# A change to a kernel

A Trainium2 kernel in Tile for eight cores. Each change is traced through the code before it is run; then its result is given, and at the end why.

## The inputs

From the reference program:

~~~python
D_MODEL = 1024
BATCH = 1
SEQ = 512
DEPTH = 1
CHUNK = 64
Q_BLOCK = 128
N_MEM = 256
HEAD_DIM = 64
A_HEADS = 4
A_QK_DIM = HEAD_DIM
A_V_DIM = 2 * HEAD_DIM
B_HEADS = 8
B_DIM = HEAD_DIM
B_LEFT_CHUNKS = 8
B_BAND = B_LEFT_CHUNKS + 1
REL_CLIP = 128
C_HEADS = 4
C_DIM = 128
D_FF = 2816
ROPE_THETA = 10000.0
EPS = 1e-6
NEG = -1e30
N_BRANCH = 3
A_Q = A_HEADS * 2 * A_QK_DIM
A_V = A_HEADS * A_V_DIM
B_W = B_HEADS * B_DIM
C_W = C_HEADS * C_DIM
BRANCH_W = 512
IN_COLS = 2 * A_Q + A_V + 3 * B_W + C_W
kernel_name = "hybrid_streaming_diff_chunk_mem_layer"
_first_inputs = setup_float32
_narrow_inputs = setup_float32
~~~

The reference program's inputs, by name, type and shape, before any split over the cores:

~~~text
x: bfloat16 [1, 512, 1024]
mem: bfloat16 [1, 256, 1024]
ffn1_norm: bfloat16 [1, 1024]
ffn1_wg: bfloat16 [1, 1024, 2816]
ffn1_wu: bfloat16 [1, 1024, 2816]
ffn1_wd: bfloat16 [1, 2816, 1024]
mix_norm: bfloat16 [1, 1024]
w_in: bfloat16 [1, 1024, 3584]
a_q_norm: bfloat16 [1, 64]
a_k_norm: bfloat16 [1, 64]
a_lambda: bfloat16 [1, 4, 64]
a_sub_norm: bfloat16 [1, 128]
b_q_norm: bfloat16 [1, 64]
b_k_norm: bfloat16 [1, 64]
b_rel_bias: bfloat16 [1, 8, 257]
mem_norm: bfloat16 [1, 1024]
w_mem_kv: bfloat16 [1, 1024, 1024]
c_q_norm: bfloat16 [1, 128]
c_k_norm: bfloat16 [1, 128]
w_gate: bfloat16 [1, 1024, 3072]
b_gate: bfloat16 [1, 3072]
w_branch: bfloat16 [1, 3, 512, 1024]
w_out: bfloat16 [1, 1024, 1024]
ffn2_norm: bfloat16 [1, 1024]
ffn2_wg: bfloat16 [1, 1024, 2816]
ffn2_wu: bfloat16 [1, 1024, 2816]
ffn2_wd: bfloat16 [1, 2816, 1024]
final_norm: bfloat16 [1, 1024]
~~~

## The kernel

This version passes the check below. Parts that the changes do not touch are left out, as marked.

~~~python
import numpy as np
import concourse.bass as bass
from concourse import mybir
BF = mybir.dt.bfloat16
F32 = mybir.dt.float32
F16 = mybir.dt.float16
ALU = mybir.AluOpType
AF = mybir.ActivationFunctionType
X = mybir.AxisListType.X
ALL8 = ("core_a", "core_b", "hbm")
GROUPS = [list(range(8))]
EPS = 1e-6
NEG = -1e30
FT = [(0, 128), (128, 128), (256, 96)]
def input_shard_spec():
    col = (None, None, ALL8)
    return {
        "ffn1_wg": col, "ffn1_wu": col, "ffn1_wd": (None, ALL8, None),
        "ffn2_wg": col, "ffn2_wu": col, "ffn2_wd": (None, ALL8, None),
        "w_mem_kv": col, "w_gate": col, "b_gate": (None, ALL8),
    }
def _np_bf16():
    import ml_dtypes
    return ml_dtypes.bfloat16
def _rope_tables():
    half = 32
    inv = 10000.0 ** (-np.arange(half, dtype=np.float32) / half)
    ang = np.arange(512, dtype=np.float32)[:, None] * inv[None, :].astype(np.float32)
    cos, sin = np.cos(ang), np.sin(ang)
    c = np.concatenate([cos, cos], 1).reshape(4, 128, 64).transpose(1, 0, 2)
    s = np.concatenate([-sin, sin], 1).reshape(4, 128, 64).transpose(1, 0, 2)
    return np.ascontiguousarray(np.stack([c, s], 1)).astype(np.float32)
PRIO = {}
class Ev:
    n = 0
    def __init__(self, t=None):
        self.t = t
        self.id = Ev.n
        Ev.n += 1
class Thread:
    def __init__(self, t, gen, prio, name):
        self.t, self.gen, self.prio, self.name = t, gen, prio, name
        self.wait, self.hint, self.pe, self.kids, self.rec = None, None, 0.0, 0, []
class Plan:
    HOP = 0.16
    def __init__(self):
        self.free = dict(V=0.0, S=0.0, T=0.0, P=0.0, D=1.2)
        self.threads, self.all = [], []
        self.cur = None
        n = dict(mm=4, tr=4, sm=3, prob=4, probT=3, silu=4, h1024=2, ktok=2, own32=3, obT=1, oaT=1, yT=1)
        self.slots = {k: [(0.0, i) for i in range(v)] for k, v in n.items()}
        self.got, self.held = [], {}
        self.waiting = []
        self.quiet = False
        self.log = []
        self.dur = None
        self.filler, self.share = None, 0.65
    def spawn(self, gen, prio=0.0, name=None):
        t = 0.0
        if self.cur:
            t = self.now()
            name = "%s.%d" % (self.cur.name, self.cur.kids)
            prio = self.cur.prio
            self.cur.kids += 1
            self.cur.rec.append(("s", name))
        th = Thread(t, gen, PRIO.get(name, prio), name)
        self.threads.append(th)
        self.all.append(th)
    def now(self):
        return max(self.cur.t, self.cur.pe)
    def run(self):
        while self.threads:
            best = None
            for th in self.threads:
                if th.wait is not None:
                    if any(e.t is None for e in th.wait):
                        continue
                    th.t = max([th.t, th.pe] + [e.t for e in th.wait])
                    th.pe = 0.0
                    th.wait = None
                s = th.t if th.hint == "T" else max(th.t, th.pe)
                if th.hint == "E":
                    s = max(s, min(self.free["S"], self.free["V"]))
                elif th.hint:
                    s = max(s, self.free[th.hint])
                k = (s - 0.06 * th.prio, -th.prio)
                if best is None or k < best[0]:
                    best = (k, th)
            assert best is not None, "threads wait on each other"
            th = self.cur = best[1]
            try:
                th.hint, w = next(th.gen)
                th.wait = None if w is None else (w if isinstance(w, (list, tuple)) else [w])
                if not (th.rec and th.rec[-1][0] == "a" and th.rec[-1][2] is False):
                    th.rec.append(("y", th.hint, [(e.id, e.const) if hasattr(e, "const") else (e.id, None) for e in th.wait or []]))
            except StopIteration:
                self.threads.remove(th)
        self.cur = None
    def acq(self, tag, n=1):
        rec = self.cur.rec
        rec.append(("a", tag, False, n))
        while len(self.slots[tag]) < n:
            e = Ev()
            self.waiting.append((tag, e))
            yield (self.cur.hint, e)
        rec[-1] = ("a", tag, True, n)
        for _ in range(n):
            self.slots[tag].sort()
            t, b = self.slots[tag].pop(0)
            self.cur.t = max(self.cur.t, t)
            if tag in ("mm", "tr", "sm"):
                self.got.append(b)
                self.held.setdefault((id(self.cur), tag), []).append(b)
    def hand_over(self, tag):
        return self.held[id(self.cur), tag].pop(0)
    def rel(self, tag, b=None):
        self.cur.rec.append(("r", tag))
        if b is None:
            b = self.held[id(self.cur), tag].pop(0) if tag in ("mm", "tr", "sm") else 0
        self.slots[tag].append((self.now(), b))
        for w in [w for w in self.waiting if w[0] == tag]:
            self.waiting.remove(w)
            w[1].t = self.now()
    def fill(self, gap):
        if self.filler and gap > 0.45:
            n = int((gap - 0.2) * (0.85 / 0.213 if self.free["T"] < 10 else self.share / 0.1313))
            for _ in range(n):
                self.filler()
    def done(self, ev, dt=0.0):
        self.cur.rec.append(("d", ev.id, dt))
        ev.t = self.now() + dt
    def mark(self):
        self.cur.rec.append(("m",))
        return self.now()
    def goto(self, t, k, dt=0.0):
        self.cur.rec.append(("g", k, dt))
        self.cur.t, self.cur.pe = t + dt, 0.0
def _free(ap_):
    n = 1
    for d in ap_.shape[1:]:
        n *= d
    return n
class Eng:
    def __init__(self, plan, name, eng):
        self.plan, self.name, self.eng = plan, name, eng
    def __getattr__(self, fn):
        f = getattr(self.eng, fn)
        def call(out, *a, **k):
# ... lines 149 to 186 left out
            return r
        return call
def kernel(tc, ins, outs):
    nc = tc.nc
    with (
        tc.sbuf_pool(name="wts", bufs=1) as wp,
        tc.sbuf_pool(name="act", bufs=1) as ap,
        tc.sbuf_pool(name="wrk", bufs=2) as wk,
        tc.psum_pool(name="psum", bufs=1) as pp,
    ):
        _body(tc, nc, ins, outs, wp, ap, wk, pp)
def _body(tc, nc, ins, outs, wp, ap, wk, pp):
    bf16 = _np_bf16()
    out = outs[0]
    plan = Plan()
    V, S, P, T = (Eng(plan, n, e) for n, e in zip("VSPT", (nc.vector, nc.scalar, nc.gpsimd, nc.tensor)))
    bank_mm = [pp.tile([128, 512], F32, name="bank_mm%d" % b) for b in range(4)]
    bank_tr = [pp.tile([128, 8, 128], F16, name="bank_tr%d" % b) for b in range(2)]
    bank_sm = [pp.tile([128, 512], F32, name="bank_sm%d" % b) for b in range(2)]
    def ps_mm(name):
        return bank_mm[plan.got.pop(0)]
    def ps_tr(name):
        b = plan.got.pop(0)
        return bank_tr[b // 2][:, 4 * (b % 2):4 * (b % 2) + 4]
    def ps_sm(name):
        b = plan.got.pop(0)
        return bank_sm[b // 2][:, 256 * (b % 2):256 * (b % 2) + 256]
    zeros = wp.tile([128, 256], BF, name="zeros")
    nc.vector.memset(zeros[:], 0.0)
    def filler():
        nc.tensor.matmul(bank_sm[1][:, 256:512], zeros[:, 0:128], zeros[:], start=False, stop=False, skip_group_check=True)
    nc.tensor.matmul(bank_sm[1][:, 256:512], zeros[:, 0:128], zeros[:], start=True, stop=False, skip_group_check=True)
    plan.filler = filler
    def stat(name, n=1):
        return wk.tile([128, n], F32, name=name, tag="st%d" % n, bufs=28 if n == 1 else 12)
    eye = np.eye(128, dtype=np.float32)
    same = (np.arange(128)[:, None] % 32 == np.arange(128)[None, :] % 32).astype(np.float32)
# ... lines 224 to 234 left out
    pid = nc.sync.partition_id()
    dma = nc.sync.dma_start
    xin = ins["x"][0].rearrange("(t p) d -> p t d", p=128)
    x_sb = ap.tile([128, 4, 1024], BF, name="x_sb", tag="b8_0")
    id16 = wp.tile([128, 128], F16, name="id16")
    crow = wp.tile([1, 3, 128], BF, name="crow")
    prow = ap.tile([1, 2944], BF, name="prow", tag="b8_3")
    PO = {}
    dma(x_sb[:, 0], xin[:, 0])
    dma(crow[:], c_rows[:])
    dma(prow[:, 0:1024], ins["ffn1_norm"][:])
    dma(x_sb[:, 1], xin[:, 1])
    dma(id16[:], c_f16[:])
    def ffn_tiles(pfx):
        wg = wp.tile([128, 8, 352], BF, name=pfx + "wg_sb", tag="wg")
        wu = wp.tile([128, 8, 352], BF, name=pfx + "wu_sb", tag="wu")
        wd = wp.tile([128, 3, 1024], BF, name=pfx + "wd_sb", tag="wd")
        sg = ins[pfx + "wg"][0].rearrange("(k p) f -> p k f", p=128)
        su = ins[pfx + "wu"][0].rearrange("(k p) f -> p k f", p=128)
        sd = ins[pfx + "wd"][0]
        def up():
            return [d for w, src in ((wg, sg), (wu, su)) for k in (0, 4) for d in (dma(w[:, k:k + 4], src[:, k:k + 4]),)]
        def down():
            return [dma(wd[:, 0:2], sd[0:256].rearrange("(k p) d -> p k d", p=128)),
                    dma(wd[0:96, 2], sd[256:352])]
        return wg, wu, wd, up, down
    wg1, wu1, wd1, up1, down1 = ffn_tiles("ffn1_")
    up1()
    for t in range(2, 4):
        dma(x_sb[:, t], xin[:, t])
    down1()
    off = 1024
    for nm, n in [("mem_norm", 1024), ("a_q_norm", 64), ("a_k_norm", 64), ("b_q_norm", 64), ("b_k_norm", 64),
                  ("c_q_norm", 128), ("c_k_norm", 128), ("a_sub_norm", 128)]:
        nc.gpsimd.dma_start(prow[:, off:off + n], ins[nm][:])
        PO[nm] = off
        off += n
    nc.gpsimd.dma_start(prow[:, off:off + 256], ins["a_lambda"].rearrange("o a b -> o (a b)"))
    idb = wp.tile([128, 2, 128], BF, name="idb")
    nc.gpsimd.dma_start(idb[:], c_bf[:])
    cf32 = wp.tile([128, 128], F32, name="cf32")
    nc.gpsimd.dma_start(cf32[:], c_f32[:])
    cgrp = wp.tile([4, 128], BF, name="cgrp")
    nc.gpsimd.dma_start(cgrp[:], c_grp[:])
    g3 = wp.tile([4, 3, 256], BF, name="g3")
    for i, nm in enumerate(["mix_norm", "ffn2_norm", "final_norm"]):
        nc.gpsimd.dma_start(g3[:, i], ins[nm][0].rearrange("(g c) -> g c", g=4))
    bgate = wp.tile([1, 384], BF, name="bgate")
    nc.gpsimd.dma_start(bgate[:], ins["b_gate"][:])
    rope = ap.tile([128, 2, 4, 64], F32, name="rope", tag="b4_4")
    nc.gpsimd.dma_start(rope[:], c_rope[:])
    mem_sb = ap.tile([128, 2, 1024], BF, name="mem_sb", tag="b4_2")
    dma(mem_sb[:], ins["mem"][0].rearrange("(t p) d -> p t d", p=128))
    brow = wp.tile([1, 257], BF, name="brow")
    dma(brow[:], ins["b_rel_bias"][0][bass.ds(pid, 1)])
    xres = ap.tile([128, 2, 256], BF, name="xres")
    xg = ins["x"][0].rearrange("(h t r) (g c) -> t g r h c", h=2, t=2, g=4)
    for t in range(2):
        for g in range(4):
            q = 32 * g + 16 * t
            dma(xres[q:q + 16], xg[t, g, bass.ds(pid * 16, 16)])
    wmem = wp.tile([128, 8, 128], BF, name="wmem")
    dma(wmem[:], ins["w_mem_kv"][0].rearrange("(k p) c -> p k c", p=128))
    win = wp.tile([128, 8, 448], BF, name="win")
    wsrc = ins["w_in"][0].rearrange("(k p) c -> p k c", p=128)
    pair = (pid >> 1) * 128
    for dst, src, n in [(0, pid * 64, 64), (64, pid * 64 + 512, 64), (128, pid * 64 + 1536, 64),
                        (192, pid * 64 + 2048, 64), (256, pair + 1024, 128), (384, pid * 64 + 2560, 64)]:
        dma(win[:, :, dst:dst + n], wsrc[:, :, bass.ds(src, n)])
    wgt = wp.tile([128, 8, 384], BF, name="wgt")
    dma(wgt[:], ins["w_gate"][0].rearrange("(k p) c -> p k c", p=128))
    wcq = wp.tile([128, 8, 512], BF, name="wcq")
    dma(wcq[:], wsrc[:, :, 3072:3584])
    wbr = ins["w_branch"][0]
    wbB = wp.tile([128, 4, 1024], BF, name="wbB")
    def hold(d, after):
        tc.add_manual_dep(d.ins, after.ins.name,
                          mybir.DependencyInfo(mybir.DependencyClass.Sync, mybir.DependencyReason.DATA), reason="load order")
    I32 = mybir.dt.int32
    def rsq(x, nm, n=1):
# ... lines 315 to 318 left out
        for it in range(2):
# ... lines 320 to 329 left out
            yield (None, None)
        return y
    def rsq_eps(ss, eps, nm, n=1):
        x = stat(nm + "x", n)
        V.tensor_scalar_add(x[:], ss, eps)
        yield ('V', None)
        return (yield from rsq(x[:], nm, n))
    def evac(dst, src):
        n = _free(dst)
        half = dst.dtype in (F16, BF) and src.dtype in (F16, BF)
        ds, dv = round(0.06 + 0.00083 * n, 4), round(0.07 + 0.0005 * n if half else 0.1 + 0.00104 * n, 4)
        plan.cur.rec.append(("e", ds, dv))
        on_s = plan.free["S"] + ds <= plan.free["V"] + dv
        plan.quiet, plan.dur = True, ds if on_s else dv
        r = S.copy(dst, src) if on_s else V.tensor_copy(dst, src)
        plan.quiet, plan.dur = False, None
        return r
# ... lines 347 to 360 left out
    def at(t):
        e = Ev(t)
        e.const = t
        return e
    epsb = wp.tile([128, 1], F32, name="epsb")
    V.memset(epsb[:], EPS)
    eps256 = wp.tile([1, 1], F32, name="eps256")
    V.memset(eps256[:], 256 * EPS)
    one32 = wp.tile([1, 128], F32, name="one32")
    V.memset(one32[:], 1.0)
    tiny = wp.tile([1, 1], F32, name="tiny")
    gx = wp.tile([128, 1024], BF, name="gx", tag="g1024")
    hT1 = [ap.tile([128, 8, 256], F16, name="hT1_%d" % H, tag="b4_%d" % H) for H in range(2)]
    hmT = ap.tile([128, 8, 256], F16, name="hmT", tag="b4_3")
    e_hT = [Ev() for _ in range(4)]
# ... lines 376 to 378 left out
    def bcast_row(dst, o, n):
        for c in range(0, n, 256):
            w = min(256, n - c)
            yield from plan.acq("sm")
            pb = ps_sm("pb")
            T.matmul(pb[:, 0:w], crow[:, 2], prow[:, o + c:o + c + w], start=True, stop=True)
            evac(dst[:, c:c + w], pb[:, 0:w])
            plan.rel("sm")
            yield (None, None)
    def t_gx():
        yield ('T', at(2.9))
        plan.free["T"] = 3.1
        for c0 in (0, 512):
            yield from plan.acq("mm")
            pb = ps_mm("pb")
            T.matmul(pb[:], crow[:, 2], prow[:, c0:c0 + 512], start=True, stop=True)
            V.tensor_copy(gx[:, c0:c0 + 512], pb[:])
            plan.rel("mm")
        plan.done(e_gx)
    def t_norm(src, gain, e_gain, dst_T, cols, nm, first, t0, ev):
        yield ('S', at(t0))
        yield from plan.acq("h1024")
        h = wk.tile([128, 1024], F16, name=nm + "h", tag="h1024", bufs=2)
        sq = h[:].bitcast(BF)
        ss = stat(nm + "ss")
        if first:
            S.activation(sq, src, AF.Square, scale=1.0 / 32, accum_out=ss[:])
            sd = stat(nm + "sd")
            S.activation(sd[:], ss[:], AF.Sqrt, bias=epsb[:])
            n_sqrt[0] += 1
            if n_sqrt[0] == 4:
                S.activation(tiny[:], epsb[0:1], AF.Tanh)
                plan.done(e_sqrt)
            yield ('V', e_gain)
            r = stat(nm + "r")
            V.reciprocal(r[:], sd[:])
        else:
            yield ('S', [e_sqrt, e_gain])
            S.activation(sq, src, AF.Square, scale=0.5, accum_out=ss[:])
            yield ('V', None)
            r = yield from rsq_eps(ss[:], 256 * EPS, nm)
        yield ('V', None)
        V.scalar_tensor_tensor(h[:], src, r[:], gain, ALU.mult, ALU.mult)
        yield ('T', None)
        for k0 in (0, 4):
            yield from plan.acq("tr")
            pt = ps_tr(nm + "pt")
            for k in range(4):
                T.transpose(pt[:, k], h[:, (k0 + k) * 128:(k0 + k + 1) * 128], id16[:])
            evac(dst_T[:, k0:k0 + 4, cols], pt[:])
            plan.rel("tr")
            if k0 == 0:
                yield (None, None)
        plan.rel("h1024")
        plan.done(ev)
    def hid_chain(gu, f, fn, hi, lo, slot, nm, ev):
        yield from plan.acq("silu")
        th = wk.tile([128, 256], F32, name=nm + "th", tag="silu", bufs=4)
        S.activation(th[0:fn], gu[0:fn, 0:256], AF.Tanh, scale=0.5)
        yield ('V', None)
        V.scalar_tensor_tensor(th[0:fn], th[0:fn], 1.0, gu[0:fn, 0:256], ALU.add, ALU.mult)
        yield ('V', None)
        if lo is not None:
            V.tensor_mul(th[0:fn], th[0:fn], gu[0:fn, 256:512])
            plan.rel("mm", slot)
            yield ('S', None)
            S.copy(hi[0:fn, f], th[0:fn])
            yield ('V', None)
            V.tensor_sub(lo[0:fn, f], th[0:fn], hi[0:fn, f])
        else:
            v3 = lambda a: a.rearrange("p (r t a) -> p r t a", r=8, t=2)
            V.tensor_mul(hi[0:fn, f].rearrange("p (t r a) -> p r t a", r=8, t=2), v3(th[0:fn]), v3(gu[0:fn, 256:512]))
            plan.rel("mm", slot)
        plan.rel("silu")
        plan.done(ev)
    def t_ffn(H, rhs_of, e_in, wg, wu, wd, split, part, nm, e_part, e_mm):
        yield ('T', e_in)
        hi = wk.tile([128, 3, 256], BF, name=nm + "hi", tag="hidhi", bufs=2)
        lo = wk.tile([128, 3, 256], BF, name=nm + "lo", tag="hidlo", bufs=2) if split else None
        e_h = [Ev() for _ in range(3)]
        for f, (f0, fn) in enumerate(FT):
            yield from plan.acq("mm")
            gu = ps_mm(nm + "gu")
            for j, w in enumerate((wg, wu)):
                for k in range(8):
                    T.matmul(gu[0:fn, 256 * j:256 * j + 256], w[:, k, f0:f0 + fn], rhs_of(k),
                             start=(k == 0), stop=(k == 7))
                if j == 0:
                    yield ('T', None)
            plan.spawn(hid_chain(gu, f, fn, hi, lo, plan.hand_over("mm"), nm, e_h[f]))
            yield ('T', None)
        hs = (hi, lo) if split else (hi,)
        for t in range(2):
            yield from plan.acq("mm", 2)
            pds = [ps_mm(nm + "pd") for _ in range(2)]
            for fs in ((0, 1), (2,)):
                yield ('T', [e_h[f] for f in fs])
                for dh in range(2):
                    for f in fs:
                        fn = FT[f][1]
                        for hx in hs:
                            T.matmul(pds[dh][:], hx[0:fn, f, 128 * t:128 * t + 128], wd[0:fn, f, 512 * dh:512 * dh + 512],
                                     start=(f == 0 and hx is hi), stop=(f == 2 and hx is hs[-1]), skip_group_check=True)
                    if t == 1 and fs == (2,) and dh == 1:
                        plan.done(e_mm)
                    if fs == (2,):
                        plan.spawn(part_evac(part, t, dh, pds[dh], e_part[2 * t + dh], plan.hand_over("mm")))
                    yield (None, None)
    def part_evac(part, t, dh, pd, ev, slot):
        evac(part[:, 2 * dh:2 * dh + 2, t], pd[:].rearrange("p (h c) -> p h c", h=2))
        plan.rel("mm", slot)
        plan.done(ev)
        yield (None, None)
    part1 = [ap.tile([128, 4, 2, 256], F32, name="part1_%d" % H, tag="b8_1") for H in range(2)]
    P1 = [ap.tile([128, 8, 256], F32, name="P1_%d" % H, tag="b8_%d" % (2 + H)) for H in range(2)]
    e_part1 = [[Ev() for _ in range(4)] for _ in range(2)]
    e_P1 = [Ev(), Ev()]
    def t_ex1(H):
        yield ('P', e_part1[H])
        coll("x", [(P1[H][:], part1[H][:].rearrange("p h t c -> p (h t) c"), dict(rearrange="R (S a) q c -> S (q a) R c"), 1024, e_P1[H])])
    gown = wp.tile([128, 3, 256], BF, name="gown")
    gqc = wp.tile([128, 640], F32, name="gqc")
# ... lines 501 to 503 left out
    gmem = wp.tile([128, 1024], BF, name="gmem", tag="g1024")
    gtab = wp.tile([128, 2, 4, 2, 64], F32, name="gtab")
    nlam = wp.tile([128, 1], F32, name="nlam")
    skew = wp.tile([128, 512], BF, name="skew")
    e_par, e_gtab, e_gq, e_gown = Ev(), Ev(), Ev(), Ev()
    def t_params():
        yield ('T', at(13.5))
        yield from bcast_row(gqc[:, 0:640], PO["a_q_norm"], 640)
        V.tensor_scalar_mul(gq32[:, 0], gq32[:, 0], 0.125)
        V.tensor_scalar_mul(gq32[:, 2], gq32[:, 2], 0.125)
        V.tensor_scalar_mul(gsub, gsub, 0.8)
        plan.done(e_gq)
        yield ('T', at(15.0))
        for i in range(3):
            yield from plan.acq("sm")
            pb = ps_sm("pbg")
            T.matmul(pb[:, 0:256], cgrp[:], g3[:, i], start=True, stop=True)
            evac(gown[:, i], pb[:, 0:256])
            plan.rel("sm")
            yield ('S', None)
        plan.done(e_gown)
        erow = ap.tile([1, 640], BF, name="erow", tag="b4_5")
        S.copy(erow[:, 0:383], brow[:, 256:257].broadcast_to([1, 383]))
        V.tensor_copy(erow[:, 383:640], brow[:, ::-1])
        yield ('V', None)
        edram = nc.dram_tensor("edram", [640], BF)
        dma(edram[:].unsqueeze(0), erow[:])
        dma(skew[:], bass.AP(edram, 0, [[1, 128], [1, 512]]))
        lrow = ap.tile([1, 4, 64], F32, name="lrow", tag="b4_6")
        lp = prow[:, 2688:2944].rearrange("p (a b) -> p a b", a=4)
        V.tensor_mul(lrow[:, 0], lp[:, 0], lp[:, 1])
        V.tensor_mul(lrow[:, 1], lp[:, 2], lp[:, 3])
        yield ('V', None)
        lsum = wp.tile([1, 2], F32, name="lsum")
        V.tensor_reduce(lsum[:], lrow[:, 0:2], X, ALU.add)
        yield ('T', None)
        yield from plan.acq("sm")
        pl = ps_sm("pl")
        T.matmul(pl[:, 0:2], one32[:], lsum[:], start=True, stop=True)
        lexp = wp.tile([128, 2], F32, name="lexp")
        S.activation(lexp[:], pl[:, 0:2], AF.Exp)
        plan.rel("sm")
        yield ('V', None)
        V.tensor_sub(nlam[:], lexp[:, 1:2], lexp[:, 0:1])
        yield ('V', None)
        V.tensor_scalar_sub(nlam[:], nlam[:], 0.2)
        yield ('T', e_hT)
        yield from bcast_row(gmem[:, 0:1024], PO["mem_norm"], 1024)
        plan.done(e_gmem)
        yield ('V', at(32.0))
        V.memset(skew[64:128, 448:512], NEG)
        plan.done(e_par)
    def t_gtab():
        yield ('P', e_gq)
        for j in range(2):
            P.tensor_mul(gtab[:, 0, :, j], rope[:, 0], gq32[:, j].unsqueeze(1).broadcast_to([128, 4, 64]))
            for hf in range(2):
                P.tensor_mul(gtab[:, 1, :, j, 32 * hf:32 * hf + 32], rope[:, 1, :, 32 * hf:32 * hf + 32],
                             gq32[:, j, 32 - 32 * hf:64 - 32 * hf].unsqueeze(1).broadcast_to([128, 4, 32]))
        plan.done(e_gtab)
        yield (None, None)
    memS = ap.tile([128, 512], F16, name="memS")
    memR = ap.tile([128, 8, 512], F16, name="memR")
    e_memS, e_memR = [Ev(), Ev()], Ev()
    def t_memkv(m):
        yield ('T', [e_hm[m], e_gq, at(19.0)])
        yield from plan.acq("sm")
        pk = ps_sm("pk")
        for k in range(8):
            T.matmul(pk[:, 0:128], hmT[:, k, 128 * m:128 * m + 128], wmem[:, k], start=(k == 0), stop=(k == 7))
        sq = wk.tile([128, 128], F32, name="mksq", tag="sq128", bufs=2)
        ss = stat("mkss")
        S.activation(sq[:], pk[:, 0:128], AF.Square, scale=16 * 128 ** -0.5, accum_out=ss[:])
        S.copy(memS[:, 256 + 128 * m:384 + 128 * m], pk[:, 0:128])
        yield ('V', None)
        r = yield from rsq_eps(ss[:], 256 * EPS, "mk")
        yield from plan.acq("ktok")
        kt = wk.tile([128, 128], F16, name="ktok", tag="ktok", bufs=2)
        V.scalar_tensor_tensor(kt[:], pk[:, 0:128], r[:], gc[:, 1], ALU.mult, ALU.mult)
        plan.rel("sm")
        yield ('T', None)
        yield from plan.acq("tr")
        pkt = ps_tr("pkt")
        T.transpose(pkt[:, 0], kt[:], id16[:])
        plan.rel("ktok")
        evac(memS[:, 128 * m:128 * m + 128], pkt[:, 0])
        plan.rel("tr")
        plan.done(e_memS[m])
    def t_memx():
        yield ('P', e_memS + [e_hRl[0]])
        coll("m", [(memR[:], memS[:], dict(repeat="R p f -> S p R f"), 1024, e_memR)])
    def own_rstd(src, nm):
        sq = wk.tile([128, 256], F32, name=nm + "sq", tag="sqown", bufs=2)
# ... lines 597 to 607 left out
    x1 = [ap.tile([128, 256], F32, name="x1_%d" % H) for H in range(2)]
    hOwn = [[ap.tile([128, 8, 32], F16, name="hOwn%d_%d" % (l, H)) for l in range(2)] for H in range(2)]
    hR = [[ap.tile([128, 8, 8, 2, 16], F16, name="hR%d_%d" % (l, H), tag="b4_%d" % (8 + l)) for l in range(2)]
          for H in range(2)]
    hN = [ap.tile([128, 2, 8, 128], F16, name="hN_%d" % i, tag="b4_%d" % (4 + i)) for i in range(4)]
    e_x1, e_hOwn = [Ev(), Ev()], [Ev(), Ev()]
    e_hRh, e_hRl = [Ev(), Ev()], [Ev(), Ev()]
    e_hN = [[Ev(), Ev()] for _ in range(4)]
    last = {}
    def t_mix(H):
        nm = "mx%d" % H
        yield ('V', [e_P1[H], e_gown])
        yield from plan.acq("own32")
        sm = wk.tile([128, 256], F32, name=nm + "sum", tag="own32", bufs=3)
        for c in (0, 128):
            V.tensor_reduce(sm[:, c:c + 128], P1[H][:, :, c:c + 128].rearrange("p r c -> p c r"), X, ALU.add)
            yield ('V', None)
        last["x1", H] = V.scalar_tensor_tensor(x1[H][:], sm[:], 0.25, xres[:, H], ALU.mult, ALU.add)
        plan.rel("own32")
        yield ('S', None)
        plan.done(e_x1[H])
        r = yield from own_rstd(x1[H][:], nm)
        yield from plan.acq("own32")
        h = wk.tile([128, 256], F32, name=nm + "h", tag="own32", bufs=3)
        V.scalar_tensor_tensor(h[:], x1[H][:], r[:], gown[:, 0], ALU.mult, ALU.mult)
        yield ('S', None)
        hl = wk.tile([128, 2, 256], F16, name=nm + "hl", tag="ownhl", bufs=2)
        S.copy(hl[:, 0], h[:])
        yield ('V', None)
        t_now = plan.mark()
        V.tensor_sub(hl[:, 1], h[:], hl[:, 0])
        t_lo = plan.mark()
        plan.rel("own32")
        for i in range(2):
            plan.goto((t_now, t_lo)[i], (1, 0)[i])
            yield from plan.acq("tr")
            pt = ps_tr(nm + "pt")
            for b in range(2):
                T.transpose(pt[:, b], hl[:, i, 128 * b:128 * b + 128], id16[:])
            dst = hOwn[H][i][:].rearrange("p (g b) t -> p b g t", b=2)
            srcv = pt[:, 0:2].rearrange("p b (g t) -> p b g t", g=4)
            (V.tensor_copy if i else S.copy)(dst, srcv)
            plan.rel("tr")
        plan.done(e_hOwn[H])
        yield ('P', None)
        fl = "p r k t a -> p r (k t a)"
        coll("h", [(hR[H][l][:].rearrange(fl), hOwn[H][l][:].rearrange("p k t -> p (k t)"), dict(repeat="R p f -> S p R f"), 512,
               (e_hRh, e_hRl)[l][H]) for l in range(2)])
        for l in range(2):
            for t in range(2):
                plan.spawn(t_unpack(H, l, t))
    def t_unpack(H, l, t):
        yield ('V', (e_hRh, e_hRl)[l][H])
        last["unp", H, l, t] = V.tensor_copy(hN[2 * H + t][:, l].rearrange("p k (r a) -> p k r a", r=8),
                                             hR[H][l][:, :, :, t].rearrange("p r k a -> p k r a"))
        plan.done(e_hN[2 * H + t][l])
        yield (None, None)
    qkT = ap.tile([128, 4, 512], F16, name="qkT")
    vt = ap.tile([128, 4, 192], F16, name="vt")
    e_qk = [Ev() for _ in range(4)]
    def t_qkv(i):
        nm = "qkv%d" % i
        yield ('T', [e_hN[i][0], e_gtab])
        yield from plan.acq("mm")
        pq = ps_mm(nm)
        for k in range(8):
            T.matmul(pq[:, 0:448], hN[i][:, 0, k], win[:, k, :], start=(k == 0), stop=False, skip_group_check=True)
            if k == 3:
                yield ('T', None)
        yield ('T', e_hN[i][1])
        for k in range(8):
            T.matmul(pq[:, 0:128], hN[i][:, 1, k], win[:, k, 0:128], start=False, stop=(k == 7), skip_group_check=True)
        sq = wk.tile([128, 256], F32, name=nm + "sq", tag="sqown", bufs=2)
        S.activation(sq[:], pq[:, 0:256], AF.Square, scale=2.0)
        tq = plan.mark()
        S.copy(vt[:, i], pq[:, 256:448])
        plan.goto(tq, 0, -0.3)
        t1 = wk.tile([128, 2, 64], F32, name=nm + "t1", tag="rt1", bufs=2)
        t2 = wk.tile([128, 2, 64], F32, name=nm + "t2", tag="rt2", bufs=2)
        pv = pq[:, 0:128].rearrange("p (j c) -> p j c", j=2)
        V.tensor_mul(t1[:], pv, gtab[:, 0, i])
        sw = lambda a: a.rearrange("p j (h c) -> p j h c", h=2)
        V.tensor_mul(sw(t2[:]), sw(pv)[:, :, ::-1], sw(gtab[:, 1, i]))
        plan.goto(tq, 0)
# ... lines 692 to 699 left out
        tm = wk.tile([128, 4, 2, 64], F16, name=nm + "tm", tag="qktok", bufs=2)
# ... lines 701 to 706 left out
        V.scalar_tensor_tensor(tm[:, 3, 1], pq[:, 192:256], r[:, 3:4], gq32[:, 3], ALU.mult, ALU.mult)
        plan.goto(t2_, 0, -0.2)
        V.scalar_tensor_tensor(tm[:, 2, 0], t1[:, 1], r[:, 1:2], tm[:, 1, 0], ALU.mult, ALU.subtract)
        V.scalar_tensor_tensor(tm[:, 0, 1], t1[:, 0], r[:, 0:1], tm[:, 0, 0], ALU.mult, ALU.subtract)
        plan.rel("mm")
        yield ('S', None)
        S.copy(tm[:, 3, 0], tm[:, 2, 0])
        yield ('T', None)
        yield from plan.acq("tr")
        pt = ps_tr(nm + "pt")
        for j in range(4):
            T.transpose(pt[:, j], tm[:, j].rearrange("p a c -> p (a c)"), id16[:])
        evac(qkT[:, :, 128 * i:128 * i + 128], pt[:])
        plan.rel("tr")
        plan.done(e_qk[i])
    oS = [ap.tile([128, 8, 2, 2, 16], F16, name="oS_%d" % H) for H in range(2)]
    oR = [ap.tile([128, 8, 2, 32], F16, name="oR_%d" % H) for H in range(2)]
    for H in range(2):
        P.memset(oS[H][64:128, :, 1], 0.0)
    e_o = [[Ev() for _ in range(4)] for _ in range(2)]
    e_oR = [Ev(), Ev()]
    def softmax(ps, n, nm):
        negm = stat(nm + "m")
        V.tensor_reduce(negm[:], ps[:, 0:n], X, ALU.max, negate=True)
        yield ('S', None)
        yield from plan.acq("prob")
        p = wk.tile([128, 512], F16, name=nm + "p", tag="prob", bufs=4)
        l = stat(nm + "l")
        S.activation(p[:, 0:n], ps[:, 0:n], AF.Exp, bias=negm[:], accum_out=l[:])
        plan.rel("mm")
        yield ('V', None)
        rl = stat(nm + "rl")
# ... lines 739 to 741 left out
        yield (None, None)
        return p
    def t_attn(i, br):
        H, t = i // 2, i % 2
# ... lines 746 to 748 left out
        nm = "at%d%d" % (i, br)
        yield from plan.acq("mm")
        ps = ps_mm(nm)
        if br == 0:
            T.matmul(ps[:, 0:n], qkT[:, 0, qs], qkT[:, 1, 0:n], start=True, stop=False, skip_group_check=True)
            T.matmul(ps[:, 0:n], qkT[0:64, 0, qs], qkT[0:64, 2, 0:n], start=False, stop=False, skip_group_check=True)
            T.matmul(ps[:, n - 128:n], crow[:, 0], crow[:, 1], start=False, stop=True, skip_group_check=True)
        else:
            T.matmul(ps[:, 0:n], qkT[64:128, 2, qs], qkT[64:128, 3, 0:n], start=True, stop=False)
            T.matmul(ps[:, 0:n], idb[:, 1], skew[:, 512 - n:512], start=False, stop=True)
        yield ('V', None)
        p = yield from softmax(ps, n, nm)
        yield from plan.acq("tr")
        pt = ps_tr(nm + "pt")
        for j in range(i + 1):
            T.transpose(pt[:, j], p[:, 128 * j:128 * j + 128], id16[:])
        plan.rel("prob")
        yield from plan.acq("probT")
        pT = wk.tile([128, 4, 128], F16, name=nm + "pT", tag="probT", bufs=3)
        evac(pT[:, 0:i + 1], pt[:, 0:i + 1])
        plan.rel("tr")
        yield ('T', None)
        m = 64 if br else 128
        vs = slice(128, 192) if br else slice(0, 128)
        yield from plan.acq("sm")
        po = ps_sm(nm + "po")
        for j in range(i + 1):
            T.matmul(po[0:m, 0:128], vt[:, j, vs], pT[:, j], start=(j == 0), stop=(j == i))
        plan.rel("probT")
        evac(oS[H][0:m, :, br, t], po[0:m, 0:128].rearrange("p (s a) -> p s a", s=8))
        plan.rel("sm")
        plan.done(e_o[H][2 * t + br])
    def t_ox(H):
        yield ('P', e_o[H])
        coll("o", [(oR[H][:].rearrange("p r b t -> p r (b t)"), oS[H][:].rearrange("p s b t a -> p s (b t a)"),
               dict(rearrange="R p S f -> S p R f"), 128, e_oR[H])])
    gS = [ap.tile([128, 2, 384], F16, name="gS_%d" % H) for H in range(2)]
    gR = [nc.dram_tensor("gR_%d" % H, [32, 8, 384], F16) for H in range(2)]
    gO = [ap.tile([128, 3, 256], F16, name="gO_%d" % H) for H in range(2)]
# ... lines 788 to 790 left out
        H, t = i // 2, i % 2
# ... lines 792 to 803 left out
    def t_gx2(H):
        yield ('P', e_gS[H])
        coll("g", [(gR[H][:], gS[H][:], dict(rearrange="R (S a) t f -> S (t a) R f"), 192, e_gR[H])])
        for g in range(4):
            dma(gO[H][32 * g:32 * g + 32],
                gR[H][:].rearrange("p r f -> p (r f)").rearrange("p (n g c) -> p g n c", n=3, g=4)[:, g])
        plan.done(e_gO[H], 4.0)
    ocT = [ap.tile([128, 4, 32], F16, name="ocT_%d" % H) for H in range(2)]
    e_oc = [Ev(), Ev()]
    def t_cattn(H):
        nm = "ca%d" % H
        yield ('T', [e_hOwn[H], e_gq])
        yield from plan.acq("sm")
        pc = ps_sm(nm)
        for k in range(8):
            for g in range(4):
                T.matmul(pc[32 * g:32 * g + 32, 0:128], hOwn[H][0][:, k], wcq[:, k, 128 * g:128 * g + 128],
                         start=(k == 0), stop=(k == 7), skip_group_check=True)
        sq = wk.tile([128, 128], F32, name=nm + "sq", tag="sq128", bufs=2)
        ss = stat(nm + "ss")
        S.activation(sq[:], pc[:, 0:128], AF.Square, scale=16.0, accum_out=ss[:])
        yield ('V', None)
        r = yield from rsq_eps(ss[:], 256 * 128 * EPS, nm)
        yield from plan.acq("ktok")
        cq = wk.tile([128, 128], F16, name=nm + "cq", tag="ktok", bufs=2)
        V.scalar_tensor_tensor(cq[:], pc[:, 0:128], r[:], gc[:, 0], ALU.mult, ALU.mult)
        plan.rel("sm")
        yield ('T', None)
        yield from plan.acq("tr")
        pt = ps_tr(nm + "pt")
        T.transpose(pt[:, 0], cq[:], id16[:])
        cqT = wk.tile([128, 128], F16, name=nm + "cqT", tag="cqT", bufs=2)
        plan.rel("ktok")
        evac(cqT[:], pt[:, 0])
        plan.rel("tr")
        yield ('T', e_memR)
        yield from plan.acq("mm")
        ps = ps_mm(nm + "s")
        for g in range(4):
            T.matmul(ps[32 * g:32 * g + 32, 0:256], cqT[:, 32 * g:32 * g + 32], memR[:, g, 0:256],
                     start=True, stop=True, skip_group_check=True)
        yield ('V', None)
        p = yield from softmax(ps, 256, nm)
        yield from plan.acq("tr")
        pt2 = ps_tr(nm + "pt2")
        for m in range(2):
            T.transpose(pt2[:, m], p[:, 128 * m:128 * m + 128], id16[:])
        plan.rel("prob")
        yield from plan.acq("probT")
        pT = wk.tile([128, 4, 128], F16, name=nm + "pT", tag="probT", bufs=3)
        evac(pT[:, 0:2], pt2[:, 0:2])
        plan.rel("tr")
        yield ('T', None)
        yield from plan.acq("sm")
        po = ps_sm(nm + "po")
        for g in range(4):
            for m in range(2):
                T.matmul(po[:, 32 * g:32 * g + 32], memR[:, 4 + g, 256 + 128 * m:384 + 128 * m],
                         pT[:, m, 32 * g:32 * g + 32], start=(m == 0), stop=(m == 1), skip_group_check=True)
        plan.rel("probT")
        evac(ocT[H][:].rearrange("p g t -> p (g t)"), po[:, 0:128])
        plan.rel("sm")
        plan.done(e_oc[H])
    x2 = [ap.tile([128, 256], F32, name="x2_%d" % H) for H in range(2)]
    h2Own = [ap.tile([128, 8, 32], F16, name="h2Own_%d" % H) for H in range(2)]
    h2R = [ap.tile([128, 8, 8, 32], F16, name="h2R_%d" % H, tag="b4_%d" % H) for H in range(2)]
    e_h2R, e_x2 = [Ev(), Ev()], [Ev(), Ev()]
    wo = []
    late = {}
    e_late = {k: Ev() for k in ("wbA", "wbB", "wbC", "wo0", "wo1", "f2up", "f2dn")}
    def to_kT(src16, dst, nm):
        yield from plan.acq("tr")
        pt = ps_tr(nm + "pt")
        for b in range(2):
            T.transpose(pt[:, b], src16[:, 128 * b:128 * b + 128], id16[:])
        evac(dst.rearrange("p (g b) t -> p b g t", b=2), pt[:, 0:2].rearrange("p b (g t) -> p b g t", g=4))
        plan.rel("tr")
    def t_post(H):
        nm = "po%d" % H
        yield ('V', [e_oR[H], e_par])
        yield from plan.acq("ktok")
        dA = wk.tile([128, 4, 32], F16, name=nm + "dA", tag="ktok", bufs=2)
# ... lines 886 to 889 left out
        def side():
            yield from plan.acq("obT")
            obT = wk.tile([128, 4, 32], F16, name=nm + "obT", tag="obT", bufs=1)
# ... lines 893 to 909 left out
            yb = wk.tile([128, 2, 256], F32, name=nm + "yb", tag="h1024", bufs=2)
# ... lines 911 to 923 left out
        sq = wk.tile([128, 128], F32, name=nm + "sq", tag="sq128", bufs=2)
# ... lines 925 to 929 left out
        dn = wk.tile([128, 128], F16, name=nm + "dn", tag="ktok", bufs=2)
# ... lines 931 to 937 left out
        oaT = wk.tile([128, 4, 32], F16, name=nm + "oaT", tag="oaT", bufs=1)
# ... lines 939 to 951 left out
        ya = wk.tile([128, 256], F32, name=nm + "ya", tag="own32", bufs=3)
# ... lines 953 to 955 left out
        y = wk.tile([128, 256], F16, name=nm + "y", tag="y16", bufs=2)
# ... lines 957 to 961 left out
        yT = wk.tile([128, 8, 32], F16, name=nm + "yT", tag="yT", bufs=1)
# ... lines 963 to 977 left out
        h2 = wk.tile([128, 256], F16, name=nm + "h2", tag="y16", bufs=2)
# ... lines 979 to 984 left out
    part2 = [ap.tile([128, 4, 2, 256], BF, name="part2_%d" % H, tag="b4_%d" % (2 + H)) for H in range(2)]
    P2 = [ap.tile([128, 8, 256], BF, name="P2_%d" % H, tag="b4_%d" % (4 + H)) for H in range(2)]
    e_part2 = [[Ev() for _ in range(4)] for _ in range(2)]
    e_P2 = [Ev(), Ev()]
    def t_ex2(H):
        yield ('P', e_part2[H])
        coll("x", [(P2[H][:], part2[H][:].rearrange("p h t c -> p (h t) c"), dict(rearrange="R (S a) q c -> S (q a) R c"), 512, e_P2[H])])
    finR = [ap.tile([128, 8, 256], BF, name="finR_%d" % H, tag="b4_%d" % (6 + H)) for H in range(2)]
    def t_final(H):
        nm = "fi%d" % H
        yield ('T', e_P2[H])
        yield from plan.acq("mm")
        pf = ps_mm(nm)
        for R in range(8):
            T.matmul(pf[:, 0:256], idb[:, 0], P2[H][:, R], start=(R == 0), stop=(R == 7))
        yield ('V', None)
        yield from plan.acq("own32")
        x3 = wk.tile([128, 256], F32, name=nm + "x3", tag="own32", bufs=3)
        V.scalar_tensor_tensor(x3[:], pf[:, 0:256], 0.25, x2[H][:], ALU.mult, ALU.add)
        plan.rel("mm")
        yield ('S', None)
        r = yield from own_rstd(x3[:], nm)
        fin = wk.tile([128, 256], BF, name=nm + "fin", tag="y16", bufs=2)
        V.scalar_tensor_tensor(fin[:], x3[:], r[:], gown[:, 2], ALU.mult, ALU.mult)
        plan.rel("own32")
        yield ('P', None)
        e = Ev()
        coll("f", [(finR[H][:], fin[:], dict(repeat="R p f -> S p R f"), 512, e)])
        ov = out[0].rearrange("(h t r a) (g c) -> h g t a r c", h=2, t=2, r=8, g=4)
        for g in range(4):
            for t in range(2):
                q = 32 * g + 16 * t
                (nc.scalar if (g + t) % 2 and H else nc.sync).dma_start(ov[H, g, t], finR[H][q:q + 16])
    def t_loads():
        def load(key, ds, kb):
            plan.cur.rec.append(("l", kb, e_late[key].id))
            plan.free["D"] = max(plan.free["D"], plan.now()) + kb / 325.0
            e_late[key].t = plan.free["D"] + 1.2
        yield (None, e_x1[0])
        d = dma(wbB[:], wbr[1].rearrange("(k p) d -> p k d", p=128))
        hold(d, last["x1", 0])
        load("wbB", [d], 1024)
        wos = ins["w_out"][0].rearrange("(k p) d -> p k d", p=128)
        yield (None, e_hN[1][1])
        wbA = late["wbA"] = ap.tile([128, 4, 1024], BF, name="wbA", tag="b8_0")
        d = dma(wbA[:], wbr[0].rearrange("(k p) d -> p k d", p=128))
        hold(d, last["unp", 0, 1, 1])
        load("wbA", [d], 1024)
        yield (None, e_x1[1])
        w = late["wbC"] = ap.tile([128, 4, 1024], BF, name="wbC", tag="b8_1")
        d = dma(w[:], wbr[2].rearrange("(k p) d -> p k d", p=128))
        hold(d, last["x1", 1])
        load("wbC", [d], 1024)
        yield (None, e_hN[3][1])
        for j in range(2):
            w = late["wo%d" % j] = ap.tile([128, 4, 1024], BF, name="wo%d" % j, tag="b8_%d" % (2 + j))
            d = dma(w[:], wos[:, 4 * j:4 * j + 4])
            hold(d, last["unp", 1, 1, 1])
            load("wo%d" % j, [d], 1024)
        ds = up2()
        load("f2up", ds, 1441)
        ds = down2()
        load("f2dn", ds, 721)
    wg2, wu2, wd2, up2, down2 = ffn_tiles("ffn2_")
    with tc.manual_schedule():
        S.activation(tiny[:], epsb[0:1], AF.Sqrt)
        def sp(gen, prio):
            nm = gen.__name__
            roots[nm] = roots.get(nm, -1) + 1
            plan.spawn(gen, prio, "%s%d" % (nm, roots[nm]))
        roots = {}
        e_mm = [Ev() for _ in range(4)]
        sp(t_gx(), prio=10)
        for i, t0 in enumerate((2.8, 3.9, 9.3, 10.2)):
            sp(t_norm(x_sb[:, i], gx[:], e_gx, hT1[i // 2], slice(128 * (i % 2), 128 * (i % 2) + 128), "n1_%d" % i, True, t0, e_hT[i]),
               prio=11 if i < 2 else 7)
        sp(t_ffn(0, lambda k: hT1[0][:, k], e_hT[0:2], wg1, wu1, wd1, True, part1[0], "f1_0", e_part1[0], e_mm[0]), prio=10)
        sp(t_ex1(0), prio=10)
        sp(t_params(), prio=8)
        sp(t_gtab(), prio=8)
        for m in range(2):
            sp(t_norm(mem_sb[:, m], gmem[:], e_gmem, hmT, slice(128 * m, 128 * m + 128), "nm_%d" % m, False, 16.0, e_hm[m]), prio=7)
        sp(t_ffn(1, lambda k: hT1[1][:, k], e_hT[2:4] + [e_mm[0]], wg1, wu1, wd1, True, part1[1], "f1_1", e_part1[1], e_mm[1]), prio=9)
        sp(t_mix(0), prio=8)
        for m in range(2):
            sp(t_memkv(m), prio=6)
        sp(t_memx(), prio=6)
        sp(t_ex1(1), prio=9)
        sp(t_mix(1), prio=9)
        sp(t_loads(), prio=0)
        for i in range(4):
            sp(t_qkv(i), prio=7 if i > 1 else 5)
            sp(t_attn(i, 0), prio=7 if i > 1 else 5)
            sp(t_attn(i, 1), prio=7 if i > 1 else 5)
            sp(t_gates(i), prio=3)
        for H in range(2):
            sp(t_ox(H), prio=6)
            sp(t_gx2(H), prio=4)
            sp(t_cattn(H), prio=3)
            sp(t_post(H), prio=6 if H == 0 else 8)
        for H in range(2):
            sp(t_ffn(H, (lambda H: lambda k: h2R[H][:, :, k])(H), [e_h2R[H], e_late["f2up"], e_late["f2dn"]] + ([e_mm[2]] if H else []),
                     wg2, wu2, wd2, False, part2[H], "f2_%d" % H, e_part2[H], e_mm[2 + H]), prio=2 if H == 0 else 6)
            sp(t_ex2(H), prio=3 if H == 0 else 6)
            sp(t_final(H), prio=2 if H == 0 else 7)
        plan.run()
        import json
        for th in plan.all:
            print("GR " + json.dumps([th.name, th.prio, th.rec]))
        print("planned", {k: round(v, 1) for k, v in plan.free.items()})
        print("OPS " + json.dumps(plan.log))
~~~

## The check

Each version is built for the chip and then run in the instruction-level simulator with its race detector on. The run must end, and the outputs must be finite and agree with the reference within bounds. A version can fail by a data race, a semaphore race, a deadlock, NaN or inf, wrong values, a read of memory that it has not written, or a refusal by the build. The simulator fills memory that was never written with NaN and refuses most reads of bytes that still belong to an earlier tile. Tile gives a tile its slot at its first write; tiles of one tag take their slots in the order in which the code first writes them, while other ready work may be reordered; a deadlock over slots is found when the kernel is built. The race detector takes semaphore waits and drains, with what follows from them, as order. Queue order serves between TensorE's matmuls and transposes, except in the row-tile case below; on another engine it does not order a compute instruction's write after an earlier compute instruction's read, whatever the distance. It also counts as data races, when nothing orders them, two engines on one PSUM bank and 32-partition quadrant, reads included; two matmuls from different row tiles of one tiling mode into one bank and quadrant; and two Pool instructions in which different Q7 cores both read or both write the same 16 partitions, the cores being counted from each operand's start partition. A wait on an engine's compute instruction covers its earlier compute instructions. Most reads of SBUF or PSUM bytes last written under another tensor's name are refused, padding included.

## Change 1, to the kernel above

~~~diff
--- before.py
+++ after.py
@@ -47,7 +47,7 @@
         self.free = dict(V=0.0, S=0.0, T=0.0, P=0.0, D=1.2)
         self.threads, self.all = [], []
         self.cur = None
-        n = dict(mm=4, tr=4, sm=3, prob=4, probT=3, silu=4, h1024=2, ktok=2, own32=3, obT=1, oaT=1, yT=1)
+        n = dict(mm=4, tr=4, sm=3, prob=4, probT=3, silu=4, h1024=2, ktok=2, own32=3, obT=1, oaT=1, yT=1, rt=2)
         self.slots = {k: [(0.0, i) for i in range(v)] for k, v in n.items()}
         self.got, self.held = [], {}
         self.waiting = []
@@ -252,16 +252,16 @@
         sg = ins[pfx + "wg"][0].rearrange("(k p) f -> p k f", p=128)
         su = ins[pfx + "wu"][0].rearrange("(k p) f -> p k f", p=128)
         sd = ins[pfx + "wd"][0]
-        def up():
-            return [d for w, src in ((wg, sg), (wu, su)) for k in (0, 4) for d in (dma(w[:, k:k + 4], src[:, k:k + 4]),)]
+        def up(mid=lambda: None):
+            ds = [dma(wg[:, k:k + 4], sg[:, k:k + 4]) for k in (0, 4)]
+            mid()
+            return ds + [dma(wu[:, k:k + 4], su[:, k:k + 4]) for k in (0, 4)]
         def down():
             return [dma(wd[:, 0:2], sd[0:256].rearrange("(k p) d -> p k d", p=128)),
                     dma(wd[0:96, 2], sd[256:352])]
         return wg, wu, wd, up, down
     wg1, wu1, wd1, up1, down1 = ffn_tiles("ffn1_")
-    up1()
-    for t in range(2, 4):
-        dma(x_sb[:, t], xin[:, t])
+    up1(lambda: [dma(x_sb[:, t], xin[:, t]) for t in range(2, 4)])
     down1()
     off = 1024
     for nm, n in [("mem_norm", 1024), ("a_q_norm", 64), ("a_k_norm", 64), ("b_q_norm", 64), ("b_k_norm", 64),
@@ -443,19 +443,21 @@
             plan.rel("mm", slot)
             yield ('S', None)
             S.copy(hi[0:fn, f], th[0:fn])
-            yield ('V', None)
-            V.tensor_sub(lo[0:fn, f], th[0:fn], hi[0:fn, f])
+            plan.done(ev[0])
+            yield ('P', None)
+            P.tensor_sub(lo[0:fn, f], th[0:fn], hi[0:fn, f])
+            plan.done(ev[1])
         else:
             v3 = lambda a: a.rearrange("p (r t a) -> p r t a", r=8, t=2)
             V.tensor_mul(hi[0:fn, f].rearrange("p (t r a) -> p r t a", r=8, t=2), v3(th[0:fn]), v3(gu[0:fn, 256:512]))
             plan.rel("mm", slot)
+            plan.done(ev[0])
         plan.rel("silu")
-        plan.done(ev)
-    def t_ffn(H, rhs_of, e_in, wg, wu, wd, split, part, nm, e_part, e_mm):
+    def t_ffn(H, rhs_of, e_in, wg, wu, wd, split, part, nm, e_part):
         yield ('T', e_in)
         hi = wk.tile([128, 3, 256], BF, name=nm + "hi", tag="hidhi", bufs=2)
         lo = wk.tile([128, 3, 256], BF, name=nm + "lo", tag="hidlo", bufs=2) if split else None
-        e_h = [Ev() for _ in range(3)]
+        e_h = [(Ev(), Ev()) for _ in range(3)]
         for f, (f0, fn) in enumerate(FT):
             yield from plan.acq("mm")
             gu = ps_mm(nm + "gu")
@@ -471,17 +473,15 @@
         for t in range(2):
             yield from plan.acq("mm", 2)
             pds = [ps_mm(nm + "pd") for _ in range(2)]
-            for fs in ((0, 1), (2,)):
-                yield ('T', [e_h[f] for f in fs])
+            for fs, i in ((((0, 1), 0), ((2,), 0), ((0, 1, 2), 1)) if split else (((0, 1), 0), ((2,), 0))):
+                yield ('T', [e_h[f][i] for f in fs])
+                last_ph = fs[-1] == 2 and i == len(hs) - 1
                 for dh in range(2):
                     for f in fs:
                         fn = FT[f][1]
-                        for hx in hs:
-                            T.matmul(pds[dh][:], hx[0:fn, f, 128 * t:128 * t + 128], wd[0:fn, f, 512 * dh:512 * dh + 512],
-                                     start=(f == 0 and hx is hi), stop=(f == 2 and hx is hs[-1]), skip_group_check=True)
-                    if t == 1 and fs == (2,) and dh == 1:
-                        plan.done(e_mm)
-                    if fs == (2,):
+                        T.matmul(pds[dh][:], hs[i][0:fn, f, 128 * t:128 * t + 128], wd[0:fn, f, 512 * dh:512 * dh + 512],
+                                 start=(f == 0 and i == 0), stop=(last_ph and f == 2), skip_group_check=True)
+                    if last_ph:
                         plan.spawn(part_evac(part, t, dh, pds[dh], e_part[2 * t + dh], plan.hand_over("mm")))
                     yield (None, None)
     def part_evac(part, t, dh, pd, ev, slot):
@@ -675,6 +675,7 @@
             if k == 3:
                 yield ('T', None)
         yield ('T', e_hN[i][1])
+        yield from plan.acq("rt")
         for k in range(8):
             T.matmul(pq[:, 0:128], hN[i][:, 1, k], win[:, k, 0:128], start=False, stop=(k == 7), skip_group_check=True)
         sq = wk.tile([128, 256], F32, name=nm + "sq", tag="sqown", bufs=2)
@@ -716,6 +717,7 @@
         pt = ps_tr(nm + "pt")
         for j in range(4):
             T.transpose(pt[:, j], tm[:, j].rearrange("p a c -> p (a c)"), id16[:])
+        plan.rel("rt")
         evac(qkT[:, :, 128 * i:128 * i + 128], pt[:])
         plan.rel("tr")
         plan.done(e_qk[i])
@@ -1053,18 +1055,17 @@
             roots[nm] = roots.get(nm, -1) + 1
             plan.spawn(gen, prio, "%s%d" % (nm, roots[nm]))
         roots = {}
-        e_mm = [Ev() for _ in range(4)]
         sp(t_gx(), prio=10)
-        for i, t0 in enumerate((2.8, 3.9, 9.3, 10.2)):
+        for i, t0 in enumerate((2.8, 3.9, 7.6, 8.4)):
             sp(t_norm(x_sb[:, i], gx[:], e_gx, hT1[i // 2], slice(128 * (i % 2), 128 * (i % 2) + 128), "n1_%d" % i, True, t0, e_hT[i]),
                prio=11 if i < 2 else 7)
-        sp(t_ffn(0, lambda k: hT1[0][:, k], e_hT[0:2], wg1, wu1, wd1, True, part1[0], "f1_0", e_part1[0], e_mm[0]), prio=10)
+        sp(t_ffn(0, lambda k: hT1[0][:, k], e_hT[0:2], wg1, wu1, wd1, True, part1[0], "f1_0", e_part1[0]), prio=10)
         sp(t_ex1(0), prio=10)
         sp(t_params(), prio=8)
         sp(t_gtab(), prio=8)
         for m in range(2):
             sp(t_norm(mem_sb[:, m], gmem[:], e_gmem, hmT, slice(128 * m, 128 * m + 128), "nm_%d" % m, False, 16.0, e_hm[m]), prio=7)
-        sp(t_ffn(1, lambda k: hT1[1][:, k], e_hT[2:4] + [e_mm[0]], wg1, wu1, wd1, True, part1[1], "f1_1", e_part1[1], e_mm[1]), prio=9)
+        sp(t_ffn(1, lambda k: hT1[1][:, k], e_hT[2:4], wg1, wu1, wd1, True, part1[1], "f1_1", e_part1[1]), prio=9)
         sp(t_mix(0), prio=8)
         for m in range(2):
             sp(t_memkv(m), prio=6)
@@ -1083,8 +1084,8 @@
             sp(t_cattn(H), prio=3)
             sp(t_post(H), prio=6 if H == 0 else 8)
         for H in range(2):
-            sp(t_ffn(H, (lambda H: lambda k: h2R[H][:, :, k])(H), [e_h2R[H], e_late["f2up"], e_late["f2dn"]] + ([e_mm[2]] if H else []),
-                     wg2, wu2, wd2, False, part2[H], "f2_%d" % H, e_part2[H], e_mm[2 + H]), prio=2 if H == 0 else 6)
+            sp(t_ffn(H, (lambda H: lambda k: h2R[H][:, :, k])(H), [e_h2R[H], e_late["f2up"], e_late["f2dn"]],
+                     wg2, wu2, wd2, False, part2[H], "f2_%d" % H, e_part2[H]), prio=2 if H == 0 else 6)
             sp(t_ex2(H), prio=3 if H == 0 else 6)
             sp(t_final(H), prio=2 if H == 0 else 7)
         plan.run()
~~~

### Trace

**Step 1, hunks in order.**
- `Plan.__init__`: a new planner tag `rt=2`.
- `ffn_tiles.up`: takes `mid`, called between the `wg` and `wu` loads; `x_sb[:, 2]` and `x_sb[:, 3]` are loaded there.
- `hid_chain`: the `lo` subtraction moves from `V` to `P`; `ev` becomes a pair, `ev[0]` after `hi`, `ev[1]` after `lo`.
- `t_ffn`: `e_mm` is dropped; `e_h` holds pairs; the down matmuls run all `hi` terms first, then all `lo` terms, in banks `pds[0..1]` (tag `mm`).
- `t_qkv`: `acq("rt")` before the second matmul group, `rel("rt")` after the transposes; it concerns tiles `rt1`, `rt2`, `qktok`, 2 buffers each.
- Spawns: norm starts 9.3, 10.2 become 7.6, 8.4; the `e_mm[0]` and `e_mm[2]` waits go.

**Step 2, planner tag.** Does `acq`/`rel` accept `rt`? The slots list is `[(0.0,0),(0.0,1)]`. `acq` pops one and appends to `got` only for `mm`, `tr`, `sm`, so no bank number leaks into `ps_mm` or `ps_tr`. `rel("rt")` sets `b = 0` and appends. Two held slots leave a third caller waiting on an `Ev` that `rel` sets. The mechanism works for this tag.

**Step 3, loads.** `up1(lambda: [...])` issues two `wg` DMAs, `x_sb[:, 2]`, `x_sb[:, 3]`, then two `wu` DMAs. The lambda reads `x_sb`, `xin` and `dma`, all bound earlier. Every half of `wg` and `wu` is still loaded, k = 0..3 and 4..7. `up2()` uses the default `mid` and returns a four-entry list as before. The norm threads' constants 7.6 and 8.4 set planner time only; the read of `x_sb` still depends on the DMA through Tile.

**Step 4, Pool subtraction.** Operands are `lo[0:fn, f]` BF16, `th[0:fn]` F32 and `hi[0:fn, f]` BF16, each from `wk`, which is SBUF. The rule in the Trainium skill's PSUM page that GpSimd cannot touch PSUM is met: `gu` is no operand here. All three start at partition 0 with fn = 128, 128, 96, so core k serves partitions 16k onward in every one of these instructions, and 96 is six whole cores.
`th` is written by V, `hi` by S, `lo` by Pool; these are cross-engine edges that Tile sees on tile accesses. The ordinary elementwise path computes in fp32 (the skill's GPSIMD page), so the residual is the one V produced, up to its rounding to BF16.

**Step 5, the silu slot.** Could `th` be overwritten while Pool reads it? `plan.rel("silu")` comes after `P.tensor_sub` is emitted, so the fifth `silu` tile's first write is emitted after the last reader of the tile it replaces. Six chains over four slots: a waiting chain holds an `mm` bank, but silu holders acquire nothing further and their engines move on. No cycle.

**Step 6, matmul flags.** First run, split, t = 0, dh = 0: phase (0,1), i = 0 issues f = 0 with `start` true, then f = 1; phase (2,), i = 0 issues f = 2, `last_ph` false because `len(hs)-1` is 1. Phase (0,1,2), i = 1 issues three with `start` false, `stop` at f = 2. One start per bank, six terms: the same sum as before.
Does anything between phases clear the bank? `pds[0]` and `pds[1]` are separate full banks held until `part_evac` releases, so another thread's start lands elsewhere. Non-split: phases (0,1), then (2,) with `last_ph` true since `len(hs)` is 1; evacuation is spawned once per dh. t = 1 repeats this with newly acquired banks. `hand_over` pops FIFO, dh = 0 first, matching `pds`.

**Step 7, events.** The lo phase waits on `e_h[f][1]`, set only in the split branch; the non-split loop never waits on index 1. The hi phases wait on `ev[0]`, set after `S.copy`, or after the `tensor_mul` in the other branch. Each `lo[0:fn, f]` is written before a matmul reading it is emitted, and only rows 0 to fn are read; row 96 onward of f = 2 is not touched.

**Step 8, removed `e_mm`: banks.** Four `mm` banks are now contested by two FFN threads. `t_ffn` hands every `gu` to its chain before asking for two at once, and `acq` pops only when both are available, so none holds one down-bank while waiting for the second. A thread holding `pds` waits on its own chains, whose `gu` banks were already acquired. If `f1_0` holds two and `f1_1` holds two, both proceed to their evacuations. No deadlock on banks. `hidhi` and `hidlo` have two buffers for the two first-FFN passes, so `f1_1` needs no earlier release.

**Step 9, removed `e_mm`: `part1`.** Both `part1_0` and `part1_1` use tag `b8_1`, one buffer. Could `part1_1` be written before the exchange of `part1_0` is emitted? `f1_1` still waits on `e_hT[2:4]`, then runs 48 up matmuls, its chains, and 12 down matmuls for t = 0 before its first evacuation. `f1_0` has the higher priority and the earlier inputs, so its 24 down matmuls fall beside the up phase of `f1_1`. Its last evacuations and `t_ex1(0)` (priority 10) should be emitted first.
Even a late collective would make no cycle if the `part1_0` evacuations and all that the earlier Pool work waits for are already queued, since it waits only on them and on earlier Pool work. The exact planner times depend on unseen `__getattr__`, so this order is likely rather than proved.

**Step 10, `f2`.** `part2_0` and `part2_1` have distinct tags `b4_2` and `b4_3`, so dropping `e_mm[2]` puts no shared slot at risk. `f2_1`'s `hi` tile takes the buffer of `f1_1`, long finished.

**Step 11, Pool queue.** Can a collective block a subtraction it depends on? `t_ex1(H)` is emitted only after all `e_part1[H]`, so every `lo` for that H is earlier on Pool. Subtractions for H = 1 behind the first exchange merely wait. The `P1_1` slot (`b8_3`, shared with `prow`) needs `t_params`' PE reads, which do not wait on the second exchange. The body of `coll` is left out.

**Step 12, `rt`.** A `t_qkv` waiting on `rt` holds an `mm` bank. The holder acquires no `mm`; after `rel("mm")` it asks for `tr`, and the printed `tr` holders do not wait for `rt`. `rel("rt")` follows the four transposes, the last reads of `tm`, so a third trip's writes are emitted after them. Lines inside `t_qkv` are partly left out. The added gate tightens order.

**Step 13, forecast.** Data edges remain covered by tile accesses, PSUM groups are intact, and the new Pool operands are legal. The riskiest new access is the earlier `part1_1` write in the shared slot `b8_1`; the `yield ('T', e_in)` on `e_hT[2:4]` plus the up phase likely keeps it behind `t_ex1(0)`. A planner interleaving that gives a slot deadlock is the remaining risk. The forecast is a pass.

Verdict before the run: it passes the check (chance of passing: 77 in 100).

### Result

The version passed the check.

## Why change 1 passed

A near version deadlocked:

~~~text
concourse.bass_interp.DeadlockException: Deadlock detected!
Tile qkv3t1_1014 (needed by I-1016, InstTensorTensor from kernel.py::184) is waiting for a slot of tag 'rt1' of pool 'wrk' (bufs=2); all of that tag's slots are held by qkv0t1_997, qkv2t1_976.
If the tiles on a line above must be live at the same time, raise bufs= for their tag or give some of them another tag.
Core 0, ins I-1017, InstTensorTensor from kernel.py::184 deadlocked waiting for instruction I-1016, InstTensorTensor from kernel.py::184 to start in instruction I-1017
[cut]
~~~

From that version to this one:

~~~diff
--- before.py
+++ after.py
@@ -48,5 +48,5 @@
         self.threads, self.all = [], []
         self.cur = None
-        n = dict(mm=4, tr=4, sm=3, prob=4, probT=3, silu=4, h1024=2, ktok=2, own32=3, obT=1, oaT=1, yT=1)
+        n = dict(mm=4, tr=4, sm=3, prob=4, probT=3, silu=4, h1024=2, ktok=2, own32=3, obT=1, oaT=1, yT=1, rt=2)
         self.slots = {k: [(0.0, i) for i in range(v)] for k, v in n.items()}
         self.got, self.held = [], {}
@@ -676,4 +676,5 @@
                 yield ('T', None)
         yield ('T', e_hN[i][1])
+        yield from plan.acq("rt")
         for k in range(8):
             T.matmul(pq[:, 0:128], hN[i][:, 1, k], win[:, k, 0:128], start=False, stop=(k == 7), skip_group_check=True)
@@ -717,4 +718,5 @@
         for j in range(4):
             T.transpose(pt[:, j], tm[:, j].rearrange("p a c -> p (a c)"), id16[:])
+        plan.rel("rt")
         evac(qkT[:, :, 128 * i:128 * i + 128], pt[:])
         plan.rel("tr")
~~~

The place that could most easily have broken is `t_qkv`. `t1`, `t2` and `tm` have `bufs=2` each, yet four `t_qkv` threads run. No yield is printed between the writes of `t1` and its last reads; the left-out lines that compute `r` must contain one for the threads to interleave there. The deciding rule is that of `tc.manual_schedule()`: each engine issues its instructions in the order in which the code writes them, so a write that waits for a slot holds up everything written after it on its engine.

The near version lacks only `rt=2`, `plan.acq("rt")` and `plan.rel("rt")`. There `qkv3t1_1014` waits for tag `rt1` while `qkv0t1_997` and `qkv2t1_976` hold both slots. The gate acts only through the planner and it cures the fault, so the planner had evidently emitted a third first write before either holder's closing reads, `V.scalar_tensor_tensor(tm[:, 2, 0], t1[:, 1], ...)` and the `tm[:, 0, 1]` line. Likely those reads stood on the vector engine behind the blocked write I-1016.

With the gate, two threads at most stand between `acq("rt")` and `rel("rt")`. Since `rel` follows the transposes, the last reads of `t1`, `t2` and `tm` are emitted before a third thread's first write. A gate holder asks for `tr` but no further `mm` bank, so threads waiting at the gate with an `mm` bank do not block it.

The earlier kernel had no such gate. Likely only its planned order protected it, which the moved norm starts and dropped `e_mm` waits could disturb.

On a chip. No chip run of this version is shown, and a pass in the simulator leaves that open.

The trace in hindsight. The forecast was right. Step 12 decided it: `rel("rt")` after the last reads puts a third trip's writes behind them. It named `tm` only, and step 13 ranked `b8_1` as the main risk instead of `rt1`. Step 9's "12 down matmuls for t = 0 before its first evacuation" holds for emission: `part_evac` is spawned after 4 + 2 + 3 = 9, but with its parent's time and priority, and `run` gives a tie to the thread listed earlier, so the parent emits the last 3 first. The data of that evacuation need only 6 of the 9, those into `pds[0]`. Step 11's "`t_params`' PE reads" omits vector reads: `lp`, a slice of `prow`, feeds `V.tensor_mul`. The pass shows that the `part1` slot does not deadlock in this build; it does not show the order that step 9 left open. Steps 9, 11 and 12 touch left-out lines; step 9's planner order was a guess.

To carry over. When a change shifts the emission order of interleaved threads in a manually scheduled kernel, check for each shared tag that a planner count of at most `bufs` spans first write to last read, or that data or events already put the last read before the write that reuses the slot.
